# A change to a kernel

A Trainium2 kernel in raw Bass. Each change is traced through the code before it is run; then its result is given, and at the end why.

## The inputs

From the reference program:

~~~python
D_MODEL = 1024
BATCH = 1
SEQ = 256
DEPTH = 2
BLOCK = 128
A_WIDTH = D_MODEL // 2
A_HEAD_DIM = 64
A_HEADS = A_WIDTH // A_HEAD_DIM
A_KV_HEADS = A_HEADS // 4
WINDOW = 128
B_WIDTH = D_MODEL - A_WIDTH
SSM_GROUP = 16
SSM_GROUPS = B_WIDTH // SSM_GROUP
SSM_STATE = 64
DT_MIN = 0.001
DT_MAX = 0.1
C_WIDTH = D_MODEL
C_HEADS = A_HEADS
C_HEAD_DIM = C_WIDTH // C_HEADS
C_KV_HEADS = C_HEADS // 4
IDX_HEADS = 8
IDX_DIM = 64
TOPK_MAX = 256
NUM_BUCKETS = 32
REL_MAX_DIST = 1024
EPS = 1e-6
NEG_INF = -1e30
EVEN_SPLITS = (A_WIDTH, A_KV_HEADS * A_HEAD_DIM, A_KV_HEADS * A_HEAD_DIM, A_WIDTH, B_WIDTH, B_WIDTH)
ODD_SPLITS = (C_WIDTH, C_KV_HEADS * C_HEAD_DIM, C_KV_HEADS * C_HEAD_DIM, C_WIDTH,
              IDX_HEADS * IDX_DIM, IDX_DIM, IDX_HEADS)
N_EVEN = (DEPTH + 1) // 2
N_ODD = DEPTH // 2
GRID_W = 64
CTX_LEN = 256
N_MIXERS = 2
N_ATTN_LAYERS = (DEPTH + 1) // 2
N_SSM_LAYERS = DEPTH // 2
HEAD_DIM = 64
N_HEADS = D_MODEL // HEAD_DIM
N_KV_HEADS = N_HEADS // 4
def setup_inputs(seed=0):
    out = dict(first_inputs(seed))
    for name, value in second_inputs(seed + 1).items():
        if name != "x":
            out[name + "_2"] = value
    return out
def setup_inputs(seed=0):
    import zlib
    import numpy as np
    out = dict(_drawn_inputs(seed))
    spreads = {}
    factors = {'norm_g': 2.772,
     'ev_q_norm_g': 8.0,
     'ev_k_norm_g': 8.0,
     'ev_sinks': 4.818,
     'ev_ssm_log_dt': 3.976,
     'ev_ssm_a_re': 200.0,
     'ev_ssm_a_im': 4.087,
     'ev_ssm_b_re': 5.222,
     'ev_ssm_b_im': 5.128,
     'ev_ssm_c_re': 5.246,
     'ev_ssm_c_im': 5.494,
     'ev_glu_b': 8.0,
     'od_q_norm_g': 8.0,
     'od_k_norm_g': 8.0,
     'ada_b_2': 3.453,
     'norm_mix_g_2': 2.819,
     'norm_ffn_g_2': 2.704,
     'attn_sinks_2': 64.0,
     'ssm_conv_b_2': 64.0,
     'ssm_D_2': 120.782,
     'ssm_norm_g_2': 23.52}
    for name, (base, spread) in spreads.items():
        noise = np.random.default_rng([zlib.crc32(name.encode()), seed]).standard_normal(out[name].shape)
        drawn = base * np.exp(spread * noise) if base else spread * noise
        out[name] = __import__('jax').numpy.asarray(drawn.astype(out[name].dtype))
    for name, factor in factors.items():
        out[name] = (out[name] * factor).astype(out[name].dtype)
    return out
~~~

## The kernel

This version passes the check below. Parts that the changes do not touch are left out, as marked.

~~~python
import math
from contextlib import ExitStack
import numpy as np
import concourse.bass as bass
from concourse import mybir
F32 = mybir.dt.float32
BF16 = mybir.dt.bfloat16
F32R = mybir.dt.float32r
ACT = mybir.ActivationFunctionType
ALU = mybir.AluOpType
AX_X = mybir.AxisListType.X
P = 128
D = 1024
KT = D // P
L = 256
# ... lines 16 to 28 left out
DI = 2048
DT_ = DI // P
GROUPS = 8
M_HEADS = 32
RING = 4
AUX = 3
AT_SCALE = 64 ** -0.5
# ... lines 36 to 41 left out
STREAM = [
# ... lines 43 to 47 left out
    ("ssm_dt", 1, KT * 2 * M_HEADS), ("ssm_in", 1, 2 * KT * P), ("ada", 2, 2 * KT * P), ("ssm_in", 23, 2 * KT * P),
    ("ada", 10, 2 * KT * P), ("ssm_out", 6, DT_ * P),
    ("ffn1a_in", 2, 2 * KT * P), ("ssm_out", 2, DT_ * P), ("ada", 4, 2 * KT * P), ("ffn1a_in", FH - 2, 2 * KT * P),
    ("ffn1a_out", KT, FH * P), ("ffn1b_in", FH, 2 * KT * P), ("ffn1b_out", KT, FH * P),
]
SLOT = 2 * KT * P
# ... lines 54 to 61 left out
LIN_TILES = [
# ... lines 63 to 65 left out
    ("ssm_heads", M_HEADS + DT_), ("ssm_out", 8), ("ffn1a_in", 2 * FH), ("ffn1a_out", 8), ("ffn1b_in", 2 * FH), ("ffn1b_out", 8),
]
AUX_TILES = [
    ("bias", 1), ("norm0", 2), ("s5_bt", 8), ("qk_norm0", 1), ("s5_bu", 4), ("over_qk_norm0", 3), ("v_tok0", 1),
    ("s5_k", 4), ("scores0", 6), ("s5_y", 2), ("probs0", 8), ("out0", 4),
    ("norm1", 2), ("wi", 1), ("index", 6), ("kq_norm1", 1), ("over_kq_norm1", 5), ("v_tok1", 1), ("scores1", 6), ("probs1", 8),
    ("out1", 8),
    ("norm2", 2), ("rope", 5), ("v_tok2", 2), ("norm3", 2),
# ... lines 74 to 80 stand in the diff
    for name, n in table:
        out[name] = at
        at += n
    return out
def t5_bucket(dist):
# ... lines 86 to 101 left out
class Memory:
    def __init__(self, tensor, at=0):
        self.tensor, self.at = tensor, at
    def take(self, *shape, rows=P):
        n = int(np.prod(shape))
        ap = self.tensor[0:rows, self.at:self.at + n]
# ... lines 108 to 133 left out
def program(nc, t):
    with ExitStack() as ctx:
# ... lines 136 to 138 left out
        def sig(name):
            if name not in sems:
                sems[name] = ctx.enter_context(nc.semaphore(name))
            return sems[name]
        blocks_of, b = {}, 0
# ... lines 144 to 147 left out
        lin_of = bases(LIN_TILES)
        aux_of = bases(AUX_TILES)
        unit_of = bases(SPLIT)
        ring = sb("ring", [P, RING, SLOT])
        xres = sb("xres", [P, KT, 2 * L])
        rcol = sb("rcol", [P, 2 * QT])
        ident = sb("ident", [P, P])
        ones = sb("ones", [P, P])
# ... lines 156 to 162 left out
        eps = sb("eps", [P, 1])
        half_pi = sb("half_pi", [P, 1])
        ARENA, HN = 31488, KT * 2 * L
# ... lines 166 to 168 left out
        arena, hn = places(("arena", [P, ARENA], F32), ("hn", [P, KT, 2 * L], F32))
# ... lines 170 to 183 left out
        lin = ctx.enter_context(nc.psum_tensor("lin", [P, RING, 2 * L], F32))
        aux = ctx.enter_context(nc.psum_tensor("aux", [P, AUX, 2 * L], F32))
# ... lines 186 to 197 left out
        at = sq0_at = mem.at
        sq0 = mem.take(5, L)
        sq_end = mem.at
        mem.at = at
# ... lines 202 to 205 left out
        mem.at = max(end, sq_end)
# ... lines 207 to 217 left out
        mem.at = sq0_at + 5 * L
        c_tmp = [mem.take(SSM_TILES, STEPS, 16)]
        mem.at = sq0_at + 3 * EV_HEADS * P
# ... lines 221 to 245 left out
        ssm_cols = sb("ssm_cols", [P, 2, DT_])
# ... lines 247 to 264 left out
        at = mem.at
        sq1 = mem.take(10, L)
        end = mem.at
        mem.at = at
        pt1 = mem.take(OD_HEADS, 3 * P)
        mem.at = max(end, mem.at)
# ... lines 271 to 284 left out
        mem.at = 22528 + HN
# ... lines 286 to 289 left out
        zs = mem.take(DT_, L)
        ys = mem.take(DT_, L)
        at = mem.at
        xc = mem.take(DT_, L)
        mem.at = at
        state = mem.take(GROUPS, 2, L)
        bm = mem.take(GROUPS, 2 * L)
        cm = mem.take(GROUPS, L)
        x_tok = mem.take(QT, DI)
        at = mem.at
        xw = mem.take(2, 2, QT, 2 * L)
        end = mem.at
        mem.at = at
        decay = [mem.take(2, 2 * L) for _ in range(3)]
        from_start = [mem.take(2, 2, L)]
        mem.at = end
        ssm_mask = mem.take(2, P)
        rows_g = mem.take(L)
        cols_all = mem.take(7 * 2 * M_HEADS)
        cols_g = cols_all[:, 0:6 * 2 * M_HEADS].rearrange("p (a b c) -> p a b c", a=3, b=QT)
        total_decay = cols_all[:, 6 * 2 * M_HEADS:].rearrange("p (a b) -> p a b", a=2)
        mem.at = 27648 + 2 * L + 2 * M_HEADS
        conv_w = mem.take(32, 4)
        bx_tok = mem.take(QT, GROUPS * P)
        cb = mem.take(2, L)
        mask_wide = mem.take(L).bitcast(BF16).rearrange("p (a b c) -> p a b c", a=2, b=QT)
        ident_low = mem.take(P // 2).bitcast(BF16)
        mem2 = Memory(hn[:].rearrange("p a b -> p (a b)"))
        bc_tok = mem2.take(QT, GROUPS * P)
        wx = mem2.take(2, QT, 2 * L)
        mem2 = Memory(mem2.tensor)
# ... lines 321 to 326 stand in the diff
        rows_neg = da[:, 0:L]
        spare = bb_t[:].rearrange("p a b c -> p (a b c)")[0:64].rearrange("p (a b) -> p a b", a=2)
        dt_tmp, dt_tmp2 = spare[:, 0, :], spare[:, 1, :]
        dt_tmp3 = b_in[:].rearrange("p a b c -> p (a b c)")[0:64]
        since_rows, log_rows = dt_tmp2[:, 0:L], dt_tmp3[:, 0:L]
        tot = stat_ssm[0:64, 0:2]
        tot_chunk, tot_pick = (small[0:64].rearrange("p a b -> p (a b)")[:, at:at + 2] for at in (48, 52))
        chunk_cols = (slice(0, P), slice(P, L))
        dt_share = cb[0:64].rearrange("p a b -> p (a b)")
        a_neg = stat_ssm[0:64, 2:3]
        w_in = [sig(f"w_in{n}") for n in range(RING)]
# ... lines 338 to 341 left out
        def full(eng, banks, tile, later=0):
            eng.wait_ge(sig(banks + "_full"), later + (lin_count(tile) if banks == "lin" else tile + 1))
        def frees(ins, banks, tile):
            sems_, n = (lin_free, RING) if banks == "lin" else (aux_free, AUX)
            ins.then_inc(sems_[tile % n], 1)
        def taken(eng, banks, tile, turns=0):
            sems_, n = (lin_free, RING) if banks == "lin" else (aux_free, AUX)
            eng.wait_ge(sems_[tile % n], turns + (tile // n + 1))
# ... lines 350 to 370 left out
        for name, n, _ in STREAM:
            first = seen.get(name, 0)
            seen[name] = first + n
            count = len(blocks_of[name])
            for m in range(first, first + n):
# ... lines 376 to 379 left out
                else:
                    stage = {"od_small": "od_ki"}.get(name, name)
                    tiles = dict(LIN_TILES)[stage] // count
# ... lines 383 to 403 left out
        def _(sp):
# ... lines 405 to 407 left out
            for name, n, cols in STREAM:
                first, skip = b0, loaded.get(name, 0)
                b0, loaded[name] = b0 + n, skip + n
                def load(i, k):
# ... lines 412 to 422 left out
                    sp.dma_start(ring[:, b % RING, 0:cols], source).then_inc(w_in[b % RING], 16)
# ... lines 424 to 433 left out
            sp.dma_start(t["out"], hn[:, :, 0:L]).then_inc(sig("stored"), 16)
            sp.wait_ge(sig("stored"), 16)
        def sum_squares(pool, own, k, width):
            total = hn[:, 0, 0:width]
            for kt in range(1, KT):
                pool.wait_ge(sig("squares"), KT * k + kt + 1)
# ... lines 440 to 460 left out
        def unit(name, u):
# ... lines 462 to 464 left out
            first, memory, places_, shift = chain(name)
            place = (unit_of[name] + u - unit_of[first] + shift) % places_
            parts = memory[place][:, :, 0:cols] if first == "ssm_dt" else memory[:, place, :, 0:cols]
            return parts, ring[:, b % RING, u % per_block * cols:(u % per_block + 1) * cols], b
        def weights_hi(act, name, u):
            parts, w, b = unit(name, u)
            act.wait_ge(w_in[b % RING], 16 * (b // RING + 1))
# ... lines 472 to 474 left out
            act.activation(parts[:, 0], w, ACT.Copy).then_inc(sig("w_high"), 1)
        def weights_lo(dve, name, u):
            parts, w, _ = unit(name, u)
            dve.wait_ge(sig("w_high"), unit_of[name] + u + 1)
            dve.tensor_tensor(parts[:, 1], w, parts[:, 0].bitcast(F32), ALU.subtract).then_inc(sig("w_low"), 1)
        @block.gpsimd
        def _(pool):
# ... lines 482 to 484 left out
            nc.gpsimd.memset(ones[:], 1.0).then_inc(sig("made"), 1)
# ... lines 486 to 515 left out
            for n in range(DT_):
                taken(pool, "lin", y_tile(n))
                nc.gpsimd.tensor_tensor(ys[:, n], ys[:, n], zs[:, n], ALU.mult).then_inc(sig("y_gated"), 1)
# ... lines 519 to 527 left out
        def act_norm(act, k, width, after=None, shift=None, split=False, meanwhile=None, before=None, later=None, last=None):
            for kt in range(KT):
# ... lines 530 to 535 left out
                act.activation(hn[:, kt, 0:width], xres[:, kt, 0:width], ACT.Square).then_inc(sig("squares"), 1)
# ... lines 537 to 541 left out
            full(act, "aux", tile)
            n = width // P
            frees(act.activation(rcol[:, 0:n], aux[:, tile % AUX, 0:n], ACT.Sqrt, scale=1.0 / D, bias=eps[:]), "aux",
                  tile)
# ... lines 546 to 560 left out
        def softmax_exps(act, own, layer, logits, stats, sinks):
            for qt in range(QT):
                act.wait_ge(sig(f"maxima{layer}"), qt + 1)
                for h in range(8):
                    ins = act.activation(logits[qt][:, h, :], logits[qt][:, h, :], ACT.Exp,
                                         bias=stats[:, 2 + qt, h:h + 1], accum_out=stats[:, 6 + qt, h:h + 1])
# ... lines 567 to 571 left out
        def roots(act, name, n, scale):
            tile = aux_of[name]
            full(act, "aux", tile)
            frees(act.activation(head_roots[:, 0:n], aux[:, tile % AUX, 0:n], ACT.Sqrt, scale=scale, bias=eps[:]),
                  "aux", tile)
        def inverses(dve, name, n):
            taken(dve, "aux", aux_of[name])
            dve.reciprocal(head_roots[:, 0:n], head_roots[:, 0:n]).then_inc(sig(name), 1)
# ... lines 580 to 582 left out
                full(dve, "aux", tile)
# ... lines 584 to 587 left out
                    frees(ins, "aux", tile)
# ... lines 589 to 591 left out
                full(act, "aux", tile)
                frees(act.activation(dst(m), src(aux[:, tile % AUX]), ACT.Copy), "aux", tile)
# ... lines 594 to 605 left out
                    full(act, "lin", tile)
# ... lines 607 to 609 left out
                          "lin", tile)
                    nth += 1
        def second_block_scalar(act, own):
# ... lines 613 to 622 left out
                full(act, "lin", tile)
                frees(act.activation(dst, lin[:, tile % RING, :], ACT.Copy), "lin", tile)
            copies(act, "v_tok2", 2, lambda ps: ps,
                   lambda n: v_tok2[:, 2 * n:2 * n + 2, :].rearrange("p a b -> p (a b)"))
            def exps(i, j):
                act.wait_ge(sig("maxima2"), 3 * i + j + 1)
                heads = slice(2 * i, 2 * i + 2)
                if j > 0:
                    tiles = slice(0, 2) if j == 1 else slice(2, 4)
                    act.activation(stat2[:, 3, heads, tiles], stat2[:, 3, heads, tiles], ACT.Exp)
                for s in range(2):
                    h = 2 * i + s
                    for n, cols in ((j, slice(0, 2 * L)),) if j < 2 else ((2, slice(0, L)), (3, slice(L, 2 * L))):
                        ins = act.activation(prob_slot(i, j, s)[:, cols], score_bank(i, j, s)[:, cols], ACT.Exp,
                                             scale=AT_SCALE, bias=stat2[:, 1, h, n:n + 1],
# ... lines 638 to 642 left out
                    full(act, "lin", tile)
                    frees(act.activation(turned_slot(i, s, n), lin[:, tile % RING, :], ACT.Copy), "lin", tile)
# ... lines 645 to 655 left out
            full(act, "lin", turned_tile(AT_PAIRS - 1, 1, 2))
# ... lines 657 to 690 left out
                    taken(act, "lin", tile)
# ... lines 692 to 694 left out
                    full(act, "lin", tile)
                    frees(act.activation(zs[:, n - 32, :], lin[:, tile % RING, 0:L], ACT.Silu), "lin", tile)
# ... lines 697 to 709 left out
            def square_y(n):
                act.wait_ge(sig("y_gated"), n + 1)
                act.activation(y_sq[:, n], ys[:, n], ACT.Square).then_inc(sig("y_squares"), 1)
            for h in range(M_HEADS):
                p, e = h // 2, h % 2
                if h == 0 or h % 4 == 2 and h < M_HEADS - 2:
# ... lines 716 to 718 left out
                    full(act, "aux", cb_tile(g))
                    frees(act.activation(cb[:, g % 2], aux[:, cb_tile(g) % AUX, 0:L], ACT.Copy), "aux", cb_tile(g))
                tile = rows_tile(h)
                full(act, "aux", tile)
                if p >= 3:
                    full(act, "lin", y_tile(p - 3))
                for d in range(2):
                    for qt in range(QT):
                        cols = slice((2 * d + qt) * P, (2 * d + qt + 1) * P)
                        ins = act.activation(decay[p % 3][:, e, cols], aux[:, tile % AUX, cols], ACT.Exp, scale=-1.0,
                                             bias=cols_g[:, 0, qt, d * 32 + h:d * 32 + h + 1])
                frees(ins, "aux", tile)
                if h in (4, 20):
                    ada_copies(act, 8 + h // 16, 1)
# ... lines 733 to 742 stand in the diff
                        weights_hi(act, "ffn1a_in", u)
            act_norm(act, 5, L, "ssm_out", (1, 3, 3), True, before=next_weights, later=11)
            ffn_scalar(act, 1, L)
            act_norm(act, 6, L, "ffn1b_out")
        def normed(dve, k, width, a, shifted=False, split=None, meanwhile=None):
            def low(kt):
                dve.wait_ge(sig("shifted"), KT * split + kt + 1)
                dve.tensor_tensor(hn_lo[:, kt, 0:width], hn[:, kt, 0:width], hn_hi[:, kt, 0:width].bitcast(F32),
                                  ALU.subtract).then_inc(sig("hn_ready"), 1)
            tile = aux_of[f"norm{k}"]
            taken(dve, "aux", tile)
            dve.reciprocal(rcol[:, 0:width // P], rcol[:, 0:width // P]).then_inc(sig("rms"), 1)
            if meanwhile is not None:
                meanwhile()
            full(dve, "aux", tile + 1)
            for kt in range(KT):
                for s in range(width // L):
                    cols = slice(s * L, (s + 1) * L)
                    ins = dve.scalar_tensor_tensor(
                        out=hn[:, kt, cols], in0=xres[:, kt, cols], scalar=a(kt, s),
                        in1=aux[:, (tile + 1) % AUX, cols], op0=ALU.mult, op1=ALU.mult)
                ins.then_inc(sig("scaled" if shifted else "hn_ready"), 1)
                if split is not None and kt >= 2:
                    low(kt - 2)
            if split is not None:
                low(KT - 2)
                low(KT - 1)
            frees(dve.tensor_copy(rcol[:, 0:1], rcol[:, 0:1]), "aux", tile + 1)
        def maxima(dve, own, layer, qt, logits, stats, sinks):
# ... lines 772 to 774 left out
            if sinks is not None:
# ... lines 776 to 793 left out
                full(dve, "aux", tile)
# ... lines 795 to 802 left out
                    in1=add, op0=ALU.mult, op1=ALU.add), "aux", tile)
                if n in (1, 5):
                    for m in range(2 if n == 1 else 3):
                        taken(dve, "aux", tile - m)
                    maxima(dve, own, layer, n // 4, logits, stats, sinks)
        def gated_tile(dve, tile, n, layer, chunk, parts):
            full(dve, "lin", tile)
# ... lines 810 to 814 left out
            frees(ins, "lin", tile)
# ... lines 816 to 832 left out
                    full(dve, "lin", tile)
                    taken(dve, "lin", tile - 1)
                    product = silu_g[:, nth % 2, 0:width]
                    frees(dve.tensor_tensor(product, lin[:, tile % RING, 0:width], product, ALU.mult), "lin", tile)
# ... lines 837 to 843 left out
        def convolve(dve, own, n):
            tile = lin_of["ssm_in"] + n
            full(dve, "lin", tile)
# ... lines 847 to 852 left out
            src = lin[:, tile % RING, 0:L * dst.shape[1]].rearrange("p (a b) -> p a b", b=L)
# ... lines 854 to 858 left out
                                           in1=dst[:, :, 0:L - 1], op0=ALU.mult, op1=ALU.add), "lin", tile)
        def modulations(dve, own, first, n):
            dve.wait_ge(sig("ada_summed"), first + n)
            tiles = slice(8 * first, 8 * (first + n))
# ... lines 863 to 867 left out
        def second_block_vector(dve, own):
            tt, ts, stt = dve.tensor_tensor, dve.tensor_scalar, dve.scalar_tensor_tensor
# ... lines 870 to 878 left out
            for n in (0, 1, 2, 3, 4):
                tile = aux_of["rope"] + n
                part = (k2 if n == 0 else q2[:, 2 * n - 2:2 * n])[:, :, 0:L]
                full(dve, "aux", tile)
                frees(tt(rope_tmp, aux[:, tile % AUX].rearrange("p (a b) -> p a b", a=2), twice(rope_cs[:, 1, :]),
                         ALU.mult), "aux", tile)
                own.link(tt(part, part, twice(rope_cs[:, 0, :]), ALU.mult))
                taken(dve, "aux", tile)
# ... lines 887 to 889 left out
            def pair_maxima(i, j):
# ... lines 891 to 903 left out
                if j > 0:
                    own.link(ins)
                    tiles = slice(0, 2) if j == 1 else slice(2, 4)
                    ins = tt(stat2[:, 3, heads, tiles], stat2[:, 1, heads, tiles], each(nsink2[:, 0, heads], 2), ALU.add)
                ins.then_inc(sig("maxima2"), 1)
            def shares(i, late):
                heads, tiles = slice(2 * i, 2 * i + 2), slice(2 * late, 2 * late + 2)
# ... lines 911 to 928 left out
                full(dve, "lin", tile)
                own.link(dve.tensor_copy(hn_hi[:, i, :], lin[:, tile % RING, :]))
                frees(tt(out_lo[:, i, :], lin[:, tile % RING, :], hn_hi[:, i, :].bitcast(F32), ALU.subtract), "lin", tile)
# ... lines 932 to 962 left out
            full(dve, "lin", tile)
            frees(ts(dt2, lin[0:64, tile % RING, :], dt_cols[:, 0:1], None, ALU.add), "lin", tile)
            taken(dve, "lin", tile)
            stt(out=dt_tmp, in0=dt2, scalar=-1.0, in1=dt2, op0=ALU.mult, op1=ALU.max).then_inc(sig("dt_abs"), 1)
# ... lines 967 to 992 left out
            for n in range(2, 44):
# ... lines 994 to 999 left out
                if n == 4:
                    dve.wait_ge(sig("dt_weights"), 1)
                    for n_ in range(2):
                        rows = slice(64 * n_, 64 * n_ + 64)
# ... lines 1004 to 1021 left out
                    full(dve, "aux", tile)
# ... lines 1023 to 1026 left out
                    frees(ins, "aux", tile)
# ... lines 1028 to 1035 left out
            def add_states(q):
                for n in range(2):
# ... lines 1038 to 1044 left out
                    full(dve, "aux", tile)
# ... lines 1046 to 1048 left out
                    frees(ins, "aux", tile)
# ... lines 1050 to 1055 left out
            def y_out(n):
                tile = y_tile(n)
                full(dve, "lin", tile)
                frees(stt(out=ys[:, n], in0=ys[:, n], scalar=ssm_cols[:, 0, n:n + 1], in1=lin[:, tile % RING, 0:L],
                          op0=ALU.mult, op1=ALU.add), "lin", tile)
            for n in range(2):
                taken(dve, "aux", aux_of["added3"] + n)
            for p in range(DT_):
                pair = (2 * p, 2 * p + 1)
                m = decay[p % 3]
                for h in pair:
                    tile = since_tile(h)
                    full(dve, "lin", tile)
                    frees(tt(from_start[p % 3][:, h % 2], lin[:, tile % RING, :].rearrange("p (a b) -> p a b", a=2),
                             twice(cm[:, h // 4, :]), ALU.mult), "lin", tile)
                for h in pair:
                    taken(dve, "aux", rows_tile(h))
                own.mark(tt(m[:, :, 0:L], m[:, :, 0:L], m[:, :, L:2 * L], ALU.add))
                if p >= 2:
                    y_out(p - 2)
# ... lines 1076 to 1091 stand in the diff
                    for u in range(2 * n - 6, 2 * n - 4):
                        weights_lo(dve, "ffn1a_in", u)
                gated_tile(dve, lin_of["ssm_out"] + n, n, 1, 2, 1)
            for n in range(RING):
                taken(dve, "lin", lin_of["ssm_out"] + KT - 1 - n)
# ... lines 1097 to 1101 left out
        def _(act):
# ... lines 1103 to 1105 left out
            act.dma_start(ident[:], t["ident"]).then_inc(sig("norm_in"), 16)
# ... lines 1107 to 1110 left out
            def bias_out():
                copies(act, "bias", 1, lambda ps: ps[0:EV_HEADS, 0:3 * P], lambda h: bias_rows)
                taken(act, "aux", aux_of["bias"])
                act.dma_start(t["skew"], bias_rows.unsqueeze(1).to_broadcast([EV_HEADS, P, 3 * P]))\
# ... lines 1115 to 1121 left out
            own.mark(act.activation(mag4, par[:, 4, :], ACT.Exp, scale=float(STEPS)))
            own.mark(act.activation(par[:, 9, :], par[:, 6, :], ACT.Sin))
            act.activation(par[:, 10, :], par[:, 7, :], ACT.Sin, scale=-1.0, bias=half_pi[:])\
# ... lines 1125 to 1130 left out
                    full(act, "lin", tile)
                    frees(act.activation(into[n], lin[:, tile % RING, 0:L], ACT.Silu if n >= 10 else ACT.Copy),
                          "lin", tile)
# ... lines 1134 to 1148 left out
            act.activation(sin_t, sin_t, ACT.Sin, scale=TWO_PI * (1 - 2e-7)).then_inc(sig("phases"), 1)
# ... lines 1150 to 1159 left out
                full(act, "aux", tile)
# ... lines 1161 to 1167 left out
                frees(act.activation(late, late, ACT.Gelu_apprx_tanh), "aux", tile)
# ... lines 1169 to 1172 left out
                full(act, "lin", tile)
                frees(act.activation(qa[:, n], lin[:, tile % RING, 0:L], ACT.Sigmoid, bias=glu_b[:, 4 + n:5 + n]),
                      "lin", tile)
# ... lines 1176 to 1178 left out
            for kt in range(KT):
                act.wait_ge(sig("hn_ready"), KT + kt + 1)
                act.activation(od_hi[:, kt, :], hn[:, kt, 0:L], ACT.Copy).then_inc(sig("od_high"), 1)
# ... lines 1182 to 1189 left out
                full(act, "lin", tile)
# ... lines 1191 to 1193 left out
                    frees(act.activation(wi_rows, lin[64:SMALL, tile % RING, 0:L], ACT.Copy), "lin", tile)
                else:
                    frees(act.activation(dst, lin[:, tile % RING, 0:L], ACT.Silu if n >= 17 else ACT.Copy), "lin", tile)
# ... lines 1197 to 1199 left out
                    full(act, "aux", tile)
                    if m >= 2:
                        act.wait_ge(sig("rel_used"), m - 1)
                    frees(act.activation(rel[:, m % 2], aux[:, tile % AUX], ACT.Relu, scale=64 ** -0.5), "aux", tile)
# ... lines 1204 to 1216 left out
        def _(dve):
            own = Count(dve, sig("dve_own"))
            tt, ts, stt = dve.tensor_tensor, dve.tensor_scalar, dve.scalar_tensor_tensor
            total = hn[:, 0, 0:L]
            for kt in range(1, KT):
                dve.wait_ge(sig("squares"), kt + 1)
# ... lines 1223 to 1239 left out
            stt(out=phase_abs, in0=phase, scalar=-1.0, in1=phase, op0=ALU.mult, op1=ALU.max).then_inc(sig("s5_phase"), 1)
# ... lines 1241 to 1320 left out
            stt(out=whole, in0=frac, scalar=-1.0, in1=frac, op0=ALU.mult, op1=ALU.max).then_inc(sig("turns"), 1)
# ... lines 1322 to 1348 left out
            for h in range(2):
                tiles = slice(8 * h, 8 * h + 8)
# ... lines 1351 to 1367 left out
                full(dve, "aux", tile)
# ... lines 1369 to 1375 left out
                full(dve, "aux", tile)
                frees(tt(cat[:, n, :], aux[:, tile % AUX, 0:L], gate_a[:, n, :], ALU.mult), "aux", tile)
            for n in range(4):
                tile = lin_of["glu"] + 2 * n
                full(dve, "lin", tile)
                taken(dve, "lin", tile + 1)
                frees(stt(out=qa[:, n], in0=lin[:, tile % RING, 0:L], scalar=glu_b[:, n:n + 1], in1=qa[:, n],
                          op0=ALU.add, op1=ALU.mult), "lin", tile)
                taken(dve, "lin", tile)
# ... lines 1385 to 1390 left out
                    full(dve, "lin", tile)
                    frees(tt(xres[:, n, 0:L], lin[:, tile % RING, 0:L], xres[:, n, 0:L], ALU.add), "lin", tile)
                    taken(dve, "lin", tile)
# ... lines 1394 to 1396 left out
            full(dve, "aux", tile)
            frees(ts(wi, aux[:, tile % AUX, 0:16].rearrange("p (a b) -> p a b", a=2), OD_HEADS ** -0.5, None,
                     ALU.mult), "aux", tile)
            taken(dve, "aux", tile)
# ... lines 1401 to 1432 left out
                full(dve, "aux", tile)
                frees(tt(q1[:, n, :], aux[:, tile % AUX, 0:L], gate1[:, n, :], ALU.mult), "aux", tile)
# ... lines 1435 to 1442 left out
        def _(pe):
            mm = nc.tensor.matmul
            def begin(banks, tile):
                sems_, n = (lin_free, RING) if banks == "lin" else (aux_free, AUX)
                if isinstance(tile, int) and tile < n:
                    return
                pe.wait_ge(sems_[tile % n], tile // n)
            def fills(ins, banks):
                ins.then_inc(sig(banks + "_full"), 1)
            def linear(name, stage, tiles, kts, rhs, width=L, m=P, norm=None, ready=None):
                for n, b in enumerate(blocks_of[name]):
                    pe.wait_ge(w_in[b % RING], (b // RING + 1) * 16)
                    for j in range(tiles):
                        tile = lin_of[stage] + n * tiles + j
                        begin("lin", tile)
                        for kt in range(kts):
                            at = (j * kts + kt) * m
                            if n == j == 0:
                                if norm is not None:
                                    pe.wait_ge(sig("hn_ready"), KT * norm + kt + 1)
                                if ready is not None:
                                    ready(kt)
                            ins = mm(lin[0:m, tile % RING, 0:width], ring[:, b % RING, at:at + m], rhs(kt),
                                     start=kt == 0, stop=kt == kts - 1)
                        fills(ins, "lin")
            def split_together(units, x, width, waits):
# ... lines 1469 to 1471 left out
                for kt in range(KT):
                    pe.wait_ge(sig("hn_ready"), waits + kt + 1)
                    x_hi, x_lo = x(kt)
                    for name, u, m in units:
                        parts, _, _ = unit(name, u)
# ... lines 1477 to 1483 left out
            def split_unit(name, u, kts, x, width, m=P, waits=None):
                parts, _, _ = unit(name, u)
# ... lines 1486 to 1488 left out
                for kt in range(kts):
                    if waits is not None:
# ... lines 1491 to 1495 left out
                    ins = mm(lin[0:m, tile % RING, 0:width], lo, x_hi, start=False, stop=kt == kts - 1)
                fills(ins, "lin")
            def split_linear(name, kts, x, width, waits=None, later=None, norm=None):
                first = 0
                if norm is not None:
                    first = 3
                    split_together([(name, u, P) for u in range(first)], x, width, KT * norm)
                for u in range(first, dict(SPLIT)[name]):
                    split_unit(name, u, kts, x, width, waits=waits if u == 0 else None)
                    if u == 3 and later is not None:
# ... lines 1506 to 1513 left out
            def ada(blocks):
                for n in range(ada_at[0], ada_at[0] + blocks):
                    b = blocks_of["ada"][n]
# ... lines 1517 to 1520 left out
                    pe.wait_ge(w_in[b % RING], 16 * (b // RING + 1))
                    for part in range(2):
                        kt = n % 4 * 2 + part
                        for q in range(4):
                            at = (4 * part + q) * L
                            ins = mm(modp[32 * q:32 * q + 32, 0:L], sc_c[:, kt, :], ring[:, b % RING, at:at + L],
# ... lines 1527 to 1539 stand in the diff
                            ins = mm(aux[:, tile % AUX, at:at + parts], src(kt)[:, qt * P:(qt + 1) * P], select,
                                     start=kt == terms[0], stop=kt == terms[-1])
                fills(ins, "aux")
            def head_rows(name, groups, parts):
                pe.wait_ge(sig(name), 1)
                for n in range(groups):
                    tile = aux_of["over_" + name] + n // 2
                    if n % 2 == 0:
                        begin("aux", tile)
                    for qt in range(QT):
                        at = (n % 2 * QT + qt) * P
                        col = (n * QT + qt) * parts
                        for part in range(parts):
                            rows = slice(part * P // parts, (part + 1) * P // parts)
                            ins = mm(aux[rows, tile % AUX, at:at + P],
                                     head_roots[:, col + part:col + part + 1].to_broadcast([P, P // parts]), ident[:],
                                     start=True, stop=True)
                    if n % 2 or n == groups - 1:
                        fills(ins, "aux")
            def norm(k, width, between=None):
                tile = aux_of[f"norm{k}"]
                begin("aux", tile)
                pe.wait_ge(sig("square_sums"), k + 1)
                for n in range(width // P):
                    ins = mm(aux[:, tile % AUX, n:n + 1], hn[:, 0, n * P:(n + 1) * P], ones[:, 0:1], start=True, stop=True)
                fills(ins, "aux")
                if between is not None:
                    between()
                begin("aux", tile + 1)
                pe.wait_ge(sig("rms"), k + 1)
                for n in range(width // P):
                    ins = mm(aux[:, (tile + 1) % AUX, n * P:(n + 1) * P], rcol[:, n:n + 1].to_broadcast([P, P]),
# ... lines 1572 to 1578 left out
            def ev_in(first, end):
                for n in range(first, end):
                    b = block_of["ev_in"] + n
                    pe.wait_ge(w_in[b % RING], 16 * (b // RING + 1))
# ... lines 1583 to 1686 left out
            for j in range(4):
                tile = aux_of["out0"] + j
                begin("aux", tile)
                for s in range(2):
                    h = j + 4 * s
                    taken(pe, "aux", aux_of["probs0"] + h)
                    rows = slice(64 * s, 64 * s + 64)
# ... lines 1694 to 1776 left out
            for n in range(5):
                tile = aux_of["rope"] + n
                begin("aux", tile)
                part = (k2 if n == 0 else q2[:, 2 * n - 2:2 * n])[:, :, 0:L]
# ... lines 1781 to 1810 left out
            def turned(i, s, parts):
                pe.wait_ge(sig("probs2"), 3 * i + 1 + (2 if parts == (2,) else s))
                for n in parts:
                    tile = turned_tile(i, s, n)
                    begin("lin", tile)
                    for m in range(2):
                        for qt in range(QT):
                            src = prob_slot(i, qt, s)[:, (2 * n + m) * P:(2 * n + m + 1) * P] if n < 2 else \
# ... lines 1819 to 1822 left out
            def pair_output(i):
# ... lines 1824 to 1828 left out
                for tokens_, kts in ((slice(0, L), range(4)), (slice(L, 2 * L), range(4, 6))):
                    for kt in kts:
                        for s in range(2):
                            rows = slice(64 * s, 64 * s + 64)
# ... lines 1833 to 1854 left out
            def w_o_part(u, kts):
# ... lines 1856 to 1858 left out
                parts, _, _ = unit("w_o", u)
# ... lines 1860 to 1914 left out
            def ssm_states(q):
                for n in range(2):
# ... lines 1917 to 1925 left out
                    fills(ins, "aux")
# ... lines 1927 to 1936 left out
            def added_states(q):
                pe.wait_ge(sig("x_weighed"), q + 1)
                for n in range(2):
                    g, tile = 2 * q + n, aux_of[f"added{q}"] + n
                    begin("aux", tile)
# ... lines 1942 to 1944 left out
                    fills(ins, "aux")
            def turn_x(q):
                turn(f"x_tok{q}", lambda n: ys[:, n, :], [(4 * q, qt) for qt in range(QT)])
            turn_x(0)
            ssm_states(3)
            turn_x(1)
            for q in range(4):
                added_states(q)
                if q < 2:
                    turn_x(q + 2)
# ... lines 1955 to 1963 stand in the diff
                    g = (i + 1) // 2
                    tile = cb_tile(g)
                    begin("aux", tile)
                    for qt in range(QT):
                        cols = slice(qt * P, (qt + 1) * P)
                        ins = mm(aux[:, tile % AUX, cols], bm[:, g, cols], cm[:, g, cols], start=True, stop=True)
                    fills(ins, "aux")
                for h in (2 * i, 2 * i + 1) if i < DT_ else ():
                    pick = [heads_split[:, d * 32 + h:d * 32 + h + 1].to_broadcast([P, P]) for d in range(2)]
                    tile = rows_tile(h)
                    begin("aux", tile)
# ... lines 1975 to 1977 left out
                    fills(ins, "aux")
                    tile = since_tile(h)
                    begin("lin", tile)
                    for d in range(2):
                        ins = mm(lin[:, tile % RING, d * L:(d + 1) * L], pick[d], rows_split[:, 1], start=True, stop=True)
                    fills(ins, "lin")
                if i >= 2:
                    n = i - 2
                    tile = y_tile(n)
                    begin("lin", tile)
# ... lines 1988 to 1990 left out
                    for step in range(6):
                        qt, d = step // 3, step % 3 - 1
                        cols = slice(qt * P, (qt + 1) * P)
                        for e in range(2):
                            h = 2 * n + e
                            heads = slice(h % 4 * 64, h % 4 * 64 + 64)
                            if d < 0:
                                src, by = x_tok[:, qt, h * 64:(h + 1) * 64], decay[n % 3][:, e, cols]
                            else:
                                src, by = state_in[d][qt][:, n // 2, heads], from_start[n % 3][:, e, d, cols]
# ... lines 2001 to 2010 stand in the diff
    kk, nn = w.shape
    a = w.reshape(kk // P, P, nn // P // per_block, per_block, P)
    return np.ascontiguousarray(a.transpose(2, 1, 3, 0, 4)).reshape(nn // P // per_block, P, -1)
def columns(v):
    a = v.reshape(v.shape[:-1] + (v.shape[-1] // P, P))
# ... lines 2016 to 2116 left out
~~~

## The check

Each version is built for the chip and then run in the instruction-level simulator with its race detector on. The run must end, and the outputs must be finite and agree with the reference within bounds. A version can fail by a data race, a semaphore race, a deadlock, NaN or inf, wrong values, a read of memory that it has not written, or a refusal by the build. The simulator fills memory that was never written with NaN and refuses most reads of bytes that still belong to an earlier tile.

## Change 1, to the kernel above

~~~diff
--- before.py
+++ after.py
@@ -74,7 +74,7 @@
     ("norm4", 2), ("ssm_rows", 1), ("bc_tok", 4), ("bx_tok", 4), ("xc_tok0", 2), ("xc_tok1", 2), ("states0", 2),
     ("xc_tok2", 2), ("states1", 2), ("xc_tok3", 2), ("states2", 2), ("x_tok0", 2), ("states3", 2), ("x_tok1", 2),
     ("added0", 2), ("x_tok2", 2), ("added1", 2), ("x_tok3", 2), ("added2", 2), ("added3", 2),
-    ("ssm_heads", M_HEADS + GROUPS), ("y_norm", 1), ("over_y_norm", GROUPS // 2), ("norm5", 2), ("norm6", 2),
+    ("ssm_heads", M_HEADS + GROUPS), ("y_sums0", 1), ("over_y0", 2), ("y_sums1", 1), ("over_y1", 2), ("norm5", 2), ("norm6", 2),
 ]
 def bases(table):
     at, out = 0, {}
@@ -321,6 +321,7 @@
         from_start += [mem2.take(2, 2, L) for _ in range(2)]
         state_in = [[state[:, :, 0], bm[:, :, L:2 * L]], [xres[:, :, L:2 * L], state[:, :, 1]]]
         y_sq = zs
+        y_roots = [hn[:, KT // 2, n * L:(n + 1) * L] for n in range(2)]
         xs_pair = arena[:, DT_ * L:3 * DT_ * L].rearrange("p (s n c) -> p n s c", s=2, n=DT_)
         dt_rows = c_bd[:].rearrange("p a b c -> p (a b c)")[0:64].rearrange("p (a b) -> p a b", a=2)
         dt2, da = dt_rows[:, 0, :], dt_rows[:, 1, :]
@@ -733,10 +734,15 @@
                 if h % 2 and h >= 13:
                     square_y(h // 2 - 6)
             ada_copies(act, 10, 1)
+            def y_root(half_):
+                tile = aux_of[f"y_sums{half_}"]
+                full(act, "aux", tile)
+                frees(act.activation(y_roots[half_], aux[:, tile % AUX, 0:L], ACT.Sqrt, scale=1.0 / L, bias=eps[:]), "aux", tile)
             for n in range(DT_ - 6, DT_):
                 square_y(n)
-            roots(act, "y_norm", 2 * GROUPS, 1.0 / L)
-            taken(act, "aux", aux_of["y_norm"])
+                if n == DT_ - 5:
+                    y_root(0)
+            y_root(1)
             def next_weights(n):
                 if n in (3, 4):
                     for u in range(2 * n - 6, 2 * n - 4):
@@ -1076,16 +1082,25 @@
                 taken(dve, "aux", cb_tile(p // 2))
                 own.settle()
                 tt(m[:, :, 0:L], m[:, :, 0:L], twice(cb[:, p // 2 % 2]), ALU.mult).then_inc(sig("mixed"), 1)
+            def y_inverse(half_):
+                taken(dve, "aux", aux_of[f"y_sums{half_}"])
+                dve.reciprocal(y_roots[half_], y_roots[half_]).then_inc(sig("y_inverse"), 1)
+            def y_normed(half_):
+                for n in range(8 * half_, 8 * half_ + 8):
+                    tile = aux_of[f"over_y{half_}"] + n // 4 % 2
+                    full(dve, "aux", tile)
+                    ins = stt(out=ys[:, n], in0=ys[:, n], scalar=ssm_cols[:, 1, n:n + 1],
+                              in1=aux[:, tile % AUX, n // 2 % 2 * L:(n // 2 % 2 + 1) * L], op0=ALU.mult, op1=ALU.mult)
+                    if n % 4 == 3:
+                        frees(ins, "aux", tile)
+                    else:
+                        ins.then_inc(sig("y_normed"), 1)
+            y_inverse(0)
             y_out(DT_ - 2)
             y_out(DT_ - 1)
-            inverses(dve, "y_norm", 2 * GROUPS)
-            for n in range(DT_):
-                tile = aux_of["over_y_norm"] + n // 4
-                full(dve, "aux", tile)
-                ins = stt(out=ys[:, n], in0=ys[:, n], scalar=ssm_cols[:, 1, n:n + 1],
-                          in1=aux[:, tile % AUX, n // 2 % 2 * L:(n // 2 % 2 + 1) * L], op0=ALU.mult, op1=ALU.mult)
-                if n % 4 == 3:
-                    frees(ins, "aux", tile)
+            y_normed(0)
+            y_inverse(1)
+            y_normed(1)
             modulations(dve, own, 8, 3)
             for n in range(KT):
                 if n in (3, 4):
@@ -1527,13 +1542,11 @@
                                      start=kt == 0, stop=kt == KT - 1)
                     ins.then_inc(sig("ada_used"), 1)
                 ada_at[0] += blocks
-            def head_sums(name, groups, parts, src, squares=None):
+            def head_sums(name, groups, parts, src):
                 tile = aux_of[name]
                 begin("aux", tile)
                 select = pair[:, 0:P:P // 2] if parts == 2 else ones[:, 0:1]
                 for n, terms in enumerate(groups):
-                    if squares is not None:
-                        pe.wait_ge(sig(squares), terms[-1] + 1)
                     for qt in range(QT):
                         at = (n * QT + qt) * parts
                         for kt in terms:
@@ -1955,9 +1968,49 @@
             for n in range(2):
                 taken(pe, "aux", aux_of["added3"] + n)
                 taken(pe, "aux", aux_of["x_tok3"] + n)
+            def y_sums(half_):
+                tile = aux_of[f"y_sums{half_}"]
+                begin("aux", tile)
+                for part in range(2):
+                    for q in range(4):
+                        n = 8 * half_ + 2 * q + part
+                        pe.wait_ge(sig("y_squares"), n + 1)
+                        ins = mm(aux[32 * q:32 * q + 32, tile % AUX, 0:L], ones[:, 0:32], y_sq[:, n, :],
+                                 start=part == 0, stop=part == 1)
+                fills(ins, "aux")
+            def y_rows(half_):
+                pe.wait_ge(sig("y_inverse"), half_ + 1)
+                for n in range(2):
+                    tile = aux_of[f"over_y{half_}"] + n
+                    begin("aux", tile)
+                    for m in range(2):
+                        rows = slice(32 * (2 * n + m), 32 * (2 * n + m) + 32)
+                        first = ident[rows, rows.start:rows.start + 1].to_broadcast([32, P])
+                        ins = mm(aux[:, tile % AUX, m * L:(m + 1) * L], first, y_roots[half_][rows], start=True, stop=True)
+                    fills(ins, "aux")
+            def y_ready(kt):
+                if kt % 4 == 3:
+                    taken(pe, "aux", aux_of[f"over_y{kt // 8}"] + kt // 4 % 2)
+                else:
+                    pe.wait_ge(sig("y_normed"), kt - kt // 4 + 1)
+            def ssm_out_parts(tiles, kts):
+                for kt in kts:
+                    y_ready(kt)
+                    for n in tiles:
+                        b = blocks_of["ssm_out"][n]
+                        tile = lin_of["ssm_out"] + n
+                        if kt == 0:
+                            pe.wait_ge(w_in[b % RING], (b // RING + 1) * 16)
+                            begin("lin", tile)
+                        ins = mm(lin[:, tile % RING, 0:L], ring[:, b % RING, kt * P:(kt + 1) * P], ys[:, kt, :],
+                                 start=kt == 0, stop=kt == DT_ - 1)
+                        if kt == DT_ - 1:
+                            fills(ins, "lin")
             for i in range(DT_ + 2):
                 if i in (5, 12, 16):
                     ada_groups((5, 12, 16).index(i) + 8)
+                if i == DT_:
+                    y_sums(0)
                 if i < 2 or 5 <= i < 9 or 12 <= i < 16:
                     ada(1)
                 if i == 0 or i % 2 and i < DT_ - 1:
@@ -2001,10 +2054,14 @@
                             ins = mm(lin[64 * e:64 * e + 64, tile % RING, cols], src, by,
                                      start=d < 0, stop=d == 1)
                     fills(ins, "lin")
-            head_sums("y_norm", [[2 * n, 2 * n + 1] for n in range(GROUPS)], 1, lambda n: y_sq[:, n, :], "y_squares")
-            head_rows("y_norm", GROUPS, 1)
-            linear("ssm_out", "ssm_out", 1, DT_, lambda kt: ys[:, kt, :], ready=lambda kt: taken(
-                pe, "aux", aux_of["over_y_norm"] + kt // 4))
+            y_rows(0)
+            ssm_out_parts(range(3), range(4))
+            y_sums(1)
+            ssm_out_parts(range(3), range(4, 8))
+            y_rows(1)
+            ssm_out_parts(range(3), range(8, DT_))
+            for n in range(3, KT):
+                ssm_out_parts((n,), range(DT_))
             feed_forward(1, 5, L)
             norm(6, L)
 def host_tiles(w, per_block):
~~~

### Trace

1. Hunks in order.
 - AUX_TILES: "y_norm" 1 + "over_y_norm" 4 become y_sums0 1, over_y0 2, y_sums1 1, over_y1 2 (5 to 6 tiles).
 - Memory: y_roots = hn[:, 4, 0:256] and hn[:, 4, 256:512].
 - ACT: y_root(0) after square_y(11), y_root(1) after square_y(15); the `roots` call and a `taken` on y_norm go.
 - DVE: y_inverse and y_normed in halves, new semaphores y_inverse and y_normed.
 - PE helpers: head_sums loses `squares`; y_sums, y_rows, y_ready and ssm_out_parts are added; y_sums(0) is issued at i == 16.
 - PE tail: interleaved y_rows, y_sums(1) and ssm_out parts replace head_sums, head_rows and linear.

2. Aux order. Number tiles from the ssm_heads base: heads are 0–39, y_sums0 = 40, over_y0 = 41, 42, y_sums1 = 43, over_y1 = 44, 45, norm5 = 46. `full` waits on the cumulative aux_full, so PE must fill in this order. Heads fill aux only for i < 16: cb needs `i % 2 and i < DT_ - 1`, and rows need `i < DT_`. y_sums(0) at i = 16 is therefore tile 40. Then come y_rows(0), y_sums(1) and y_rows(1). The order matches.

3. Does any `begin` on aux starve? Tile 40 needs tile 37 freed. Tiles 38 and 39 are rows 30 and 31, so 37 is row 29, freed by ACT at h = 29. That needs y_tile(11), issued at i = 13. Tiles 41 and 42 need rows 30 and 31, freed by ACT in the same loop. Tile 43 needs 40, freed by y_root(0). Tiles 44 and 45 need 41 and 42, freed by y_normed(0) at n = 3 and n = 7. Tile 46 needs 43, freed by y_root(1). Each release precedes its need.

4. Can y_sums(0) block the engines it waits for? It waits for y_squares up to 8. In the head loop `square_y(h // 2 - 6)` gives n = 7 at h = 27. That needs y_out(7), which DVE issues at p = 9, from y_tile(7) at PE i = 9. ACT's last head needs y_tile(12), at i = 14. All of this is issued before i = 16. ACT then does ada_copies(10), whose ada_groups(10) stands before y_sums(0) on PE. Nothing there depends on a later PE instruction.

5. DVE runs y_inverse(0) before y_out(14). Is that a cycle? y_inverse(0) waits for ACT's y_root(0), which follows squares 10 and 11. Those need y_out(10) and y_out(11), done at p = 12 and 13. Square 12 onwards comes later, and y_sums(0) needs no y_out(14). The chain closes without y_out(14). On PE, y_tile(15) reuses the lin slot of since(30), freed at p = 15, so it does not wait for DVE's tail either.

6. Lin slots. The last ssm_heads lin tiles are since30, since31, y13, y14, y15. With RING = 4, ssm_out 0 takes since31's bank, 1 takes y13's, 2 takes y14's, and 3 takes y15's. y14 is freed by y_out(14), which DVE issues before y_normed(0); y_normed(0) is also what kt = 0 waits for. Three accumulations stay open in three different banks, so one start does not clear another's bits. Fills happen at kt == 15 for n = 0, 1, 2, then for 3 to 7: ascending, as lin_full requires.

7. Ring. The ten ada blocks are used by i = 0–1, 5–8 and 12–15. ssm_out blocks 0 to 5 follow consecutively; holding 0, 1 and 2 uses three of four slots, and no block outside these is needed first. ffn1a blocks are loaded only after releases of blocks 2 and 3. The release conditions in SP are left out, but the fills they would count keep their number and order.

8. Arithmetic of y_sums. Group q of half 0 is n = 2q and 2q + 1; the loop visits 0, 2, 4, 6 with start, then 1, 3, 5, 7. Outputs go to partitions 32q to 32q + 31. The Trainium skill's PSUM page gives a start the range of bank × quadrant, so the four groups do not disturb each other. The moving operand is [128, 256], the result 32 equal rows of token sums. All 128 partitions are written before ACT reads aux[:, slot, 0:L]. Scale 1.0 / L equals 1/256, the channels of two tiles: right.

9. y_rows. Over tile n, half m uses rows 32(2n + m), i.e. 0, 32, then 64, 96. `first` is the identity column with its one at rows.start, broadcast to [32, 128]; K = 32 agrees on both operands, and both start at the same partition. Output [128, 256] is row rows.start on every partition. y_normed reads column n // 2 % 2 of tile n // 4 % 2: n = 0 reads tile 0 column 0, n = 6 tile 1 column 1, n = 13 tile 1 column 0. These are groups 0, 3 and 6. Start partition 96 is named legal on the tensor engine page.

10. Bank question: m = 0 and m = 1 write one bank from different row tiles, with no wait between. The PSUM page warns that such writes can collide on silicon. On the printed code both come from PE, to disjoint columns, each start=True and stop=True, and matmuls start and complete in program order by the tensor engine page. So the bytes and bits come out right if the simulator executes PE in order. Whether its detector reports row-tile overlap is not shown. This stays open as the main risk.

11. Is hn[:, 4] free? Flat range 2048 to 2559. mem2 is reset, then from_start[1] and [2] take 0–1023 and 1024–2047, ending exactly below. bc_tok is 0–2047 and wx 2048–4095. wx's consumers in the state passes are left out in part; those on PE precede y_sums(0) in PE order, and ACT writes y_roots only after `full` on tile 40. The next writer is act_norm 5's Square, behind ssm_out results, which need kt = 15 and thus y_rows(1). No overwrite is visible.

12. y_normed counts. Increments at n = 0, 1, 2, 4, 5, 6, 8 give 1, 2, 3, 4, 5, 6, 7; y_ready waits kt - kt // 4 + 1: kt 0 → 1, 4 → 4, 8 → 7, 14 → 12. For kt = 3, 7, 11, 15 it waits on the freed over tile: tiles 41, 42, 44, 45. Only DVE increments y_normed. aux_free has increments from ACT and DVE, but a slot's next tile begins only after the previous release, so no wait can be met by the wrong one.

13. In-place ys. y_normed(0) overwrites ys[0..7] after over_y0, which follows squares 0 to 7, hence pool's gating too. y_normed(1) follows squares 8 to 15 through y_inverse(1). PE reads ys[kt] only after y_ready.

14. Removed waits. The ACT `taken` on y_norm only waited for its own Sqrt. DVE now takes y_root's completion, and ACT's next writes wait behind ssm_out. The removed `squares` argument has its printed caller removed as well; other head_sums calls are left out.

15. Weighing: slots, counts, group indices and lifetimes agree. The riskiest new access is the pair of row-tile matmuls into one over_y bank; PE program order and disjoint columns close it for the values. The y_roots bytes are closed by the `full` on y_sums. The forecast is a pass, with a bank conflict report as the main alternative.

Verdict before the run: it passes the check (chance of passing: 70 in 100).

### Result

The version failed with a data race.

~~~text
PsumBankConflict: PSUM bank conflict (core 0): PE WRITE(aux) and the earlier PE WRITE(aux) both use PSUM bank 4, partitions 0-31, and nothing orders them: the earlier instruction is PE instruction #5910 and engine PE is only synchronized with PE instructions through #5885. PSUM collision: two Tensor Engine matmuls from different row tiles (stationary operands at SBUF partitions 0 and 32, tiling mode 32x128) write the same PSUM bank quadrant (partitions 0-127 and 0-127) without ordering. The PE array runs different row tiles of one tiling mode concurrently; on trn2 this is NRT error 1004 (PSUM_COLLISION) at 4 or more fp32 columns per matmul and silently wrong sums at 1-2 columns.
Prior Instruction I-12240 :  PE Matmult wait:S[aux_free0]>=59 out=[dt.float32@aux_set:[[1536, 128], [1, 256]]] in=[dt.float32@hn_set+2048:[[4096, 32], [1, 256]], dt.float32@ident_set:[[128, 32], [0, 128]]] start_tensor_calc=True stop_tensor_calc=True tile_size=(32, 128) tile_position=(0, 0) 
Current Instruction I-12241 :  PE Matmult out=[dt.float32@aux_set+256:[[1536, 128], [1, 256]]] in=[dt.float32@hn_set+133120:[[4096, 32], [1, 256]], dt.float32@ident_set+4128:[[128, 32], [0, 128]]] start_tensor_calc=True stop_tensor_calc=True tile_size=(32, 128) tile_position=(32, 0)  update:S[aux_full]++1
~~~

## Trying a fix

Step 10 found this fault: instructions I-12240 and I-12241 are the m = 0 and m = 1 matmuls of y_rows(0), row tiles 0 and 32, both writing PSUM bank 4. Both must use one row tile; contracting all 128 partitions does that without a wait, in both halves.

~~~diff
--- before.py
+++ after.py
@@ -1985,7 +1985,7 @@
                     begin("aux", tile)
                     for m in range(2):
-                        rows = slice(32 * (2 * n + m), 32 * (2 * n + m) + 32)
-                        first = ident[rows, rows.start:rows.start + 1].to_broadcast([32, P])
-                        ins = mm(aux[:, tile % AUX, m * L:(m + 1) * L], first, y_roots[half_][rows], start=True, stop=True)
+                        row = 32 * (2 * n + m)
+                        first = ident[:, row:row + 1].to_broadcast([P, P])
+                        ins = mm(aux[:, tile % AUX, m * L:(m + 1) * L], first, y_roots[half_], start=True, stop=True)
                     fills(ins, "aux")
             def y_ready(kt):
~~~

Every y_rows matmul now spans all 128 rows, so no two row tiles meet in a bank. The identity column keeps only its own row; the other rows add zero times a finite root, since y_sums, y_root and y_inverse write all 128 partitions. Counts and slots stay as they were. The remaining risk lies behind the first stop: left-out users of hn[:, 4] or of the lin slots and the ring. The traced order makes a pass likely. Chance of passing: 82 in 100.

The patched version passed the check.

The run confirms that full-height operands in `y_rows` clear the conflict report and that the values pass; the patched version was not run on a chip. The patch cures the fault and gives up only the 32-row slices and any overlap of the two matmuls. "Both must use one row tile" is too strong: a wait between them, or a bank each, would also meet the rule. The printed code shows no other place to mend.

## Why change 1 failed

The rule is on the Trainium skill's PSUM page: different row tiles may not write one bank and quadrant at the same time, disjoint columns included, and software must order them. The slices at 64 and 96, for n = 1, break it in the same way.

Before the change `head_rows` stayed inside it, because its stationary operand, `head_roots[...]` broadcast, and `ident[:]` cover all 128 partitions, so all its matmuls use one row tile.

The fault is real on a chip too: the PSUM page measured error 1004 from 4 columns per matmul, and these have 256.

The trace in hindsight. Step 10 went wrong in its weighing. It found the right pair, cited the collision warning and left it open as the main risk, but took the values as right because "matmuls start and complete in program order", "if the simulator executes PE in order". Step 15 then closed the risk with "PE program order and disjoint columns close it for the values".

Starting and completing in order does not mean running one at a time. The tensor engine page lets row tiles overlap, with starts about 4 ns apart, and the PSUM page names the row-tile case separately. The printed `rows`, with K = 32 and different start partitions, and the absence of a wait between the two `mm` calls sufficed to predict the failure.

Step 9 treated the 32-row operands as merely legal.

`y_sums` contracts all 128 rows and changes only column tiles, and the patched version keeps it. Steps 2, 6 and 12, on which the order of the tiles and the counts rest, hold.

To carry over. When a change slices matmul operands to fewer than 128 partitions, list the row tile, the tiling mode and the output bank × quadrant of neighbouring matmuls; two different row tiles of one tiling mode on one bank and quadrant need a wait or an explicit drain between them, and neither PE queue order nor disjoint columns replaces it.
